# A change to a kernel

A Trainium2 kernel in raw Bass. Each change is traced through the code before it is run; then its result is given, and at the end why.

## The inputs

From the reference program:

~~~python
D_MODEL = 2048
BATCH = 1
SEQ = 256
DEPTH = 1
DEC_BATCH = 8
DEC_SEQ = 4
PAST_LEN = 1024
PAGE_SIZE = 128
HEAD_DIM = 128
N_MIX_HEADS = D_MODEL // HEAD_DIM
MEM_HEADS = 4
FOX_HEADS = (N_MIX_HEADS - MEM_HEADS) // 2
HGRN_HEADS = N_MIX_HEADS - MEM_HEADS - FOX_HEADS
FOX_W = FOX_HEADS * HEAD_DIM
HGRN_W = HGRN_HEADS * HEAD_DIM
MEM_W = MEM_HEADS * HEAD_DIM
MIX_W = FOX_W + HGRN_W + MEM_W
IN_W = 3 * FOX_W + FOX_HEADS + 4 * HGRN_W + MEM_W
MEM_TOKENS = 256
Q_BLOCK = 128
HGRN_CHUNK = 64
N_GROUPS = 4
EXPERTS_PER_GROUP = 8
N_EXPERTS = N_GROUPS * EXPERTS_PER_GROUP
EXPERT_FF = D_MODEL // 4
TOP_K = 2
MOE_BLOCK = 128
EPS = 1e-6
FOX_FORGET_BIAS = 2.0
kernel_name = 'hymba_fox_hgrn2_hier_moe_step'
~~~

The reference program's inputs, by name, type and shape:

~~~text
x_prompt: float32 [1, 256, 2048]
x_sample: float32 [8, 4, 2048]
cache_fox_k: float32 [1, 80, 128, 6, 128]
cache_fox_v: float32 [1, 80, 128, 6, 128]
cache_fox_logf: float32 [1, 80, 128, 6]
cache_mem_k: float32 [1, 8, 256, 4, 128]
cache_mem_v: float32 [1, 8, 256, 4, 128]
state_hgrn: float32 [1, 8, 6, 128, 128]
page_table: int32 [8, 8]
mem_prompt: float32 [1, 256, 2048]
g_attn_norm: float32 [1, 2048]
w_in: float32 [1, 2048, 5894]
b_fox_f: float32 [1, 6]
g_fox_q: float32 [1, 128]
g_fox_k: float32 [1, 128]
lb_logits: float32 [2, 768]
g_hgrn_out: float32 [1, 128]
g_mem_norm: float32 [1, 2048]
w_mem_kv: float32 [1, 2048, 1024]
g_mem_q: float32 [1, 128]
g_mem_k: float32 [1, 128]
w_out: float32 [1, 2048, 2048]
g_ffn_norm: float32 [1, 2048]
w_router_group: float32 [1, 2048, 4]
b_router_group: float32 [1, 4]
w_router_expert: float32 [1, 2048, 32]
b_router_expert: float32 [1, 32]
w_gate_e: float32 [1, 32, 2048, 512]
w_up_e: float32 [1, 32, 2048, 512]
w_down_e: float32 [1, 32, 512, 2048]
~~~

## The kernel

This version passes the check below. Parts that the changes do not touch are left out, as marked.

~~~python
from contextlib import ExitStack
import concourse.bass as bass
from concourse import mybir
D = 2048
P = 128
KC = D // P
SEQ = 256
NB, NL = 8, 4
NS = NB * NL
T = SEQ + NS
TILES = [(0, P), (P, P), (SEQ, NS)]
MEM = 256
HF, HG, HM = 6, 6, 4
# ... lines 14 to 16 left out
NPG, PG = 8, 128
# ... lines 18 to 26 left out
SCALE = float(P) ** -0.5
# ... lines 28 to 39 left out
def build(nc, x_prompt, x_sample, cache_fox_k, cache_fox_v, cache_fox_logf, cache_mem_k, cache_mem_v,
# ... lines 41 to 46 left out
    ALU, ACT, AX = mybir.AluOpType, mybir.ActivationFunctionType, mybir.AxisListType
# ... lines 48 to 51 left out
    w_kv_d = w_mem_kv[0].rearrange("(k p) n -> p k n", p=P)
# ... lines 53 to 65 left out
    with ctx:
# ... lines 67 to 71 left out
        ident = sb("ident", [P, P])
# ... lines 73 to 83 left out
        cols = sb("cols", [P, 65])
        eps_t = sb("eps_t", [P, 1])
        one_t = sb("one_t", [P, 1])
        lbw = sb("lbw", [P, 6, HG])
        gq = sb("gq", [P, 5])
        ssq = sb("ssq", [P, 8])
        rstd = sb("rstd", [P, 8])
        b_f = sb("b_f", [HF, 1])
        G_ATT, G_MEM, G_FFN = cols[:, 0:KC], cols[:, KC:2 * KC], cols[:, 2 * KC:3 * KC]
        g_fq, g_fk, g_hn, g_mq, g_mk = (cols[:, 48 + n:49 + n] for n in range(5))
        lb0, lb1 = cols[:, 53:59], cols[:, 59:65]
# ... lines 95 to 107 left out
        CAT = RAW + NBLK * T
        MRAW = CAT + KC * T
        MTOK = MRAW + 8 * MEM
        TOK = MTOK + 2 * 1024
        WORK = TOK + 9 * FW
# ... lines 113 to 115 left out
        junk = view(CAT, D)
        junk_dve = view(CAT + D, D)
# ... lines 118 to 120 left out
        memT = view(TOK, KC, MEM)
        ktok, vtok = (view(TOK + n * 3 * FW, 3, FW) for n in range(2))
        xT = view(WORK, KC, T)
        wslot = [view(WORK + KC * T + n * KC * 384, KC, 384) for n in range(2)]
# ... lines 125 to 204 left out
        g_ffn_r = sb("g_ffn_r", [P, KC])
# ... lines 206 to 262 left out
        lfpages = view(MTOK, PG * HF)[0:NB * NPG]
# ... lines 264 to 272 left out
        PS = ctx.enter_context(nc.psum_tensor("PS", [P, 8, 512], f32))
        consts_set = sem("consts_set")
        rows_in = sem("rows_in")
        cols_filled = sem("cols_filled")
        cols_set = sem("cols_set")
        gains_set = sem("gains_set")
        tok_in = [sem(f"tok_in{n}") for n in range(5)]
        ssq_clear = sem("ssq_clear")
        ssq_done = sem("ssq_done")
        sqrt_done = sem("sqrt_done")
        scaled = sem("scaled")
        tT_filled = sem("tT_filled")
        tT_drained = sem("tT_drained")
        w_in_slot = [sem(f"w_in_slot{n}") for n in range(2)]
        wff_in = sem("wff_in")
        blk_filled = sem("blk_filled")
        blk_drained = sem("blk_drained")
# ... lines 290 to 304 left out
        lfpages_in = sem("lfpages_in")
        lfp_filled = sem("lfp_filled")
        lfp_drained = sem("lfp_drained")
# ... lines 308 to 362 left out
        lb_diff = sem("lb_diff")
# ... lines 364 to 397 left out
        k_in = tok_in + [sem(f"k_in{n}") for n in range(5, NPG)]
# ... lines 399 to 401 left out
        kt_act = sem("kt_act")
        kt_dve = sem("kt_dve")
        q_clear = sem("q_clear")
        q_set = sem("q_set")
        d_scored = sem("d_scored")
# ... lines 407 to 412 stand in the diff
        d_oc = sem("d_oc")
        d_ot = sem("d_ot")
        d_t = sem("d_t")
        d_tc = sem("d_tc")
        d_pv = sem("d_pv")
        d_out = sem("d_out")
        dve_step = sem("dve_step")
        NORM = [(mem_tok_in[:, 0], P, 3), (mem_tok_in[:, 1], P, 4),
                (x_tok[:, 0], P, 0), (x_tok[:, 1], P, 1), (x_tok[:, 2], NS, 2)]
# ... lines 422 to 428 stand in the diff
        NORMS += [(cat[:, 6 + h, :], T, 4) for h in range(HG)]
        NB0 = len(NORMS)
        NORMS += [(raw[:, MQ + h, :], T, 2) for h in range(HM)]
        assert NN == len(NORMS) and NA == 16
        SUMS = [range(4 * q, 4 * q + 4) for q in range(4)] + [range(NA, NA + 4), range(NA + 4, NA + 6), range(NB0, NN)]
# ... lines 434 to 437 left out
        def by_token_fills(dst, b0):
            return [(dst[0:n, t, h0 * P:(h0 + m) * P], n, [raw[:, b0 + h, t0:t0 + n] for h in range(h0, h0 + m)])
                    for t, (t0, n) in enumerate(TILES) for h0, m in ((0, 4), (4, 2))]
# ... lines 441 to 458 left out
        def width(u):
            fox, h, qb = UNITS[u]
            return (qb + 1) * P if fox else MEM
# ... lines 462 to 471 left out
        def _(sp):
            for n, d in ((0, mem_tok_d[0]), (1, mem_tok_d[1])):
                sp.dma_start(NORM[n][0], d).then_inc(tok_in[n], 16)
            sp.dma_start(rows[0:16, :], g_attn_norm[0].rearrange("(k p) -> k p", p=P)).then_inc(rows_in, 16)
            sp.dma_start(rows[16:32, :], g_mem_norm[0].rearrange("(k p) -> k p", p=P)).then_inc(rows_in, 16)
            sp.dma_start(rows[32:48, :], g_ffn_norm[0].rearrange("(k p) -> k p", p=P)).then_inc(rows_in, 16)
# ... lines 478 to 488 stand in the diff
            sp.dma_start(wslot[0][:, :, 0:256], w_kv_d[:, :, 768:1024]).then_inc(w_in_slot[0], 16)
            hg0 = FF_COL + HF
            with sp.Fori(0, 3) as g:
                sp.wait_ge(blk_filled, g * 6 + 6)
                sp.dma_start(wslot[1][:, :, 0:2 * P], w_in_d[:, :, ds(g * 2 * P + hg0, 2 * P)]).then_inc(w_in_slot[1], 16)
                sp.dma_start(wslot[1][:, :, 2 * P:3 * P], w_in_d[:, :, ds(g * 2 * P + (hg0 + FW), P)]).then_inc(w_in_slot[1], 16)
                sp.wait_ge(blk_filled, g * 6 + 8)
                sp.dma_start(wslot[0][:, :, 0:P], w_in_d[:, :, ds(g * 2 * P + (hg0 + FW + P), P)]).then_inc(w_in_slot[0], 16)
                sp.dma_start(wslot[0][:, :, P:3 * P], w_in_d[:, :, ds(g * 2 * P + (hg0 + 2 * FW), 2 * P)]).then_inc(w_in_slot[0], 16)
            for half in (1, 0):
                sp.wait_ge(blk_filled, 26 - 2 * half)
                for k in (0, KC // 2):
                    sp.dma_start(wslot[half][:, k:k + KC // 2, :], w_in_d[:, k:k + KC // 2, 384 * (1 - half):384 * (2 - half)]).then_inc(w_in_slot[half], 16)
            for i in range(2):
                for half in (1, 0):
                    sp.wait_ge(blk_filled, 6 * i + 32 - 3 * half)
                    col = (i + 1) * FW + 384 * (1 - half)
                    sp.dma_start(wslot[half], w_in_d[:, :, col:col + 384]).then_inc(w_in_slot[half], 16)
            mq0, gt0 = IN_W - MW, IN_W - MW - FW
            sp.wait_ge(blk_filled, 41)
            sp.dma_start(wslot[1], w_in_d[:, :, mq0:mq0 + 384]).then_inc(w_in_slot[1], 16)
            sp.wait_ge(blk_filled, 44)
            sp.dma_start(wslot[0][:, :, 0:P], w_in_d[:, :, mq0 + 384:mq0 + 512]).then_inc(w_in_slot[0], 16)
            sp.dma_start(wslot[0][:, :, P:3 * P], w_in_d[:, :, gt0:gt0 + 2 * P]).then_inc(w_in_slot[0], 16)
            sp.wait_ge(blk_filled, 47)
            sp.dma_start(wslot[1], w_in_d[:, :, gt0 + 2 * P:gt0 + 5 * P]).then_inc(w_in_slot[1], 16)
            no = 0
            sp.wait_ge(tk_drained, NTF)
            for dst_p, dst_s, src in ((fox_k_p, fox_k_s, ktok), (fox_v_p, fox_v_s, vtok)):
                sp.dma_start(dst_p[0, 0].rearrange("(a t) h d -> t a (h d)", t=P), src[:, 0:2, :]).then_inc(out_done, 16)
                sp.dma_start(dst_s[0].rearrange("b l h d -> (b l) (h d)"), src[0:NS, 2, :]).then_inc(out_done, 16)
# ... lines 520 to 529 left out
            def load_key_page(b, g, first=False):
# ... lines 531 to 533 left out
                sp.dma_start(kpage[g], k_pages[ds(page, 1)].rearrange("g t n -> t (g n)")).then_inc(k_in[g], 16)
# ... lines 535 to 539 left out
            sp.dma_start(wslot[0][:, :, 0:P], w_in_d[:, :, gt0 + 5 * P:gt0 + 6 * P]).then_inc(w_in_slot[0], 16)
# ... lines 541 to 559 left out
            for t, (t0, n) in enumerate(TILES):
# ... lines 561 to 568 left out
            def load_unit(p, g, x):
                src = (w_gate_r, w_up_r, w_down_r)[g // 2]
                sp.dma_start(group_unit(g, x).rearrange("p (k n) -> p k n", n=src.shape[4]),
                             src[ds(p * XQ + x, 1), g % 2].rearrange("e p k n -> p (e k) n")).then_inc(group_in[g % 3], 16)
            def load_last_unit(x):
                sp.dma_start(group_unit(GROUPS - 1, x)[:, 0:D], w_down_q[(QUADS - 1) * XQ + x, 2]).then_inc(group_in[2], 16)
            def load_last_columns():
                for c in range(4):
                    cols = slice(c * 512, (c + 1) * 512)
                    for x in range(XQ):
                        sp.dma_start(group_unit(GROUPS - 1, x)[:, D + c * 512:D + (c + 1) * 512],
                                     w_down_q[(QUADS - 1) * XQ + x, 3, :, cols]).then_inc(last_in[c], 16)
# ... lines 581 to 617 left out
            def expert_loads(e, first=False):
                for c in range(2):
                    cols = slice(c * 256, (c + 1) * 256)
                    if not first:
                        sp.wait_ge(mg_filled, e * 4 + (2 * c - 2))
                    for q in range(2):
                        sp.dma_start(wg_u[c][:, 8 * q:8 * q + 8, :],
                                     w_gate_r[ds(e, 1), q, :, :, cols].rearrange("e p k n -> p (e k) n")).then_inc(unit_in[2 * c], 16)
                    if not first:
                        sp.wait_ge(mu_filled, e * 4 + (2 * c - 2))
                    for q in range(2):
                        sp.dma_start(wu_u[c][:, 8 * q:8 * q + 8, :],
                                     w_up_r[ds(e, 1), q, :, :, cols].rearrange("e p k n -> p (e k) n")).then_inc(unit_in[2 * c + 1], 16)
                for c in range(2):
                    cols = slice(c * 1024, (c + 1) * 1024)
                    if not first:
                        sp.wait_ge(md_filled, e * NPART + (6 * c - 5))
                    sp.dma_start(wd_u[c], w_down_d[ds(e, 1), :, :, cols].rearrange("e p k n -> p (e k) n")).then_inc(unit_in[4 + c], 16)
# ... lines 636 to 649 left out
        def _(pool):
            n_set = 0
            def fill(ap, v):
                nonlocal n_set
                pool.memset(ap, v).then_inc(consts_set, 1)
                n_set += 1
            def pick(ap, op, value, base, pattern, cm):
                nonlocal n_set
                pool.wait_ge(consts_set, n_set)
                pool.affine_select(out=ap, in_=ap, compare_op=op, fill=value, base=base, pattern=pattern,
                                   channel_multiplier=cm).then_inc(consts_set, 1)
                n_set += 1
            fill(ident[:, :], 0.0)
            fill(ones[:, :], 1.0)
            pick(ident[:, :], ALU.not_equal, 1.0, 0, [[-1, P]], 1)
            fill(eps_t[:, :], EPS)
            fill(one_t[:, :], 1.0)
# ... lines 667 to 690 left out
            assert n_set == N_CONSTS, n_set
            pool.dma_start(ptab[:, :], page_table.rearrange("b (g a) -> (b g) a", a=1)).then_inc(ptab_in, 16)
            pool.wait_ge(ptab_in, 16)
            pool.indirect_dma_start(out=lfpages, out_offset=None, in_=logf_d,
                                    in_offset=bass.IndirectOffsetOnAxis(ap=ptab[:, 0:1], axis=0)).then_inc(lfpages_in, 16)
            pool.wait_ge(lfp_filled, 1)
# ... lines 697 to 740 left out
                    load_values(i * 2 + (u + 2), u)
            pool.wait_ge(d_pv, NB - 1)
            load_mem_values(NB - 1)
            pool.wait_ge(wo_drained, KC)
            pool.memset(h_scaled[:, 2, :], 0.0).then_inc(consts_set, 1)
# ... lines 746 to 767 stand in the diff
                act.wait_ge(blk_filled, j + 1)
                act.activation(mraw[:, j, :], PS[:, j, 0:MEM], ACT.Copy).then_inc(blk_drained, 1)
            for n, j in enumerate(ORDER):
                act.wait_ge(blk_filled, 8 + n + 1)
                act.activation(raw[:, 6 * (n // 2) + n % 2, :], PS[:, j, 0:T], ACT.Copy).then_inc(blk_drained, 1)
            def group_prep(g, hq, hf, hi):
                act.wait_ge(blk_drained, g * 6 + 14)
# ... lines 775 to 777 left out
                act.activation(gW[0], hf, ACT.Sigmoid, scale=-1.0)
                act.activation(gV, hi, ACT.Copy).then_inc(hg_prep, 1)
            with act.Fori(0, 2) as g:
                group_prep(g, raw[:, ds(g * 2 + HQ, 2), :], raw[:, ds(g * 2 + HFG, 2), :], raw[:, ds(g * 2 + HI, 2), :])
                for n, j in enumerate(ORDER):
                    act.wait_ge(blk_filled, g * 6 + (14 + n + 1))
                    act.activation(raw[:, ds(g * 2 + (6 * (n // 2) + n % 2 + 2), 1), :], PS[:, j:j + 1, 0:T], ACT.Copy).then_inc(blk_drained, 1)
            group_prep(2, raw[:, HQ + 4:HQ + 6, :], raw[:, HFG + 4:HFG + 6, :], raw[:, HI + 4:HI + 6, :])
            for n, j in enumerate(ORDER):
                act.wait_ge(blk_filled, 26 + n + 1)
                act.activation(raw[:, FQ + n, :], PS[:, j, 0:T], ACT.Copy).then_inc(blk_drained, 1)
            def block_out(n):
                act.wait_ge(blk_filled, LAST0 + n + 1)
                act.activation(raw[:, LAST[n], :], PS[:, n % 2, 0:T], ACT.Copy).then_inc(blk_drained, 1)
            def square(n):
                src, w, g = NORMS[n]
                act.activation(sq_of[SLOT[n]][:, 0:w], src, ACT.Square).then_inc(hn_sq, 1)
            act.wait_ge(parity_set, 1)
            act.wait_ge(hg_done, 4)
            for f in range(6):
                t, c, m = f // 2, (f % 2) * 4, 4 - 2 * (f % 2)
                act.wait_ge(vt_filled, f + 1)
                src = PS[:, 6 + f % 2, 0:m * P]
                if t < 2:
                    act.activation(vpar[:, 0, t, c * P:(c + m) * P], src, ACT.Copy, scale=parity[:, 0:1])
                    act.activation(vpar[:, 1, t, c * P:(c + m) * P], src, ACT.Copy, scale=parity[:, 1:2]).then_inc(vt_drained, 1)
                else:
                    act.activation(vsam[:, c * P:(c + m) * P], src[0:NS], ACT.Copy).then_inc(vt_drained, 1)
            block_out(0)
            for h in range(HG):
# ... lines 808 to 810 left out
                act.activation(ktil[:, 0:2, :], PS[:, 2, 0:2 * P].rearrange("p (a k) -> p a k", a=2), ACT.Copy)
                act.activation(ktil[0:NS, 2, :], PS[0:NS, 2, 2 * P:3 * P], ACT.Copy).then_inc(kt2_drained, 1)
                if h < 4:
                    act.wait_ge(blk_drained, LAST0 + 1)
# ... lines 815 to 818 left out
                else:
                    act.wait_ge(blk_drained, LAST0 + 2)
# ... lines 821 to 824 left out
            def tokens_out(n):
                dst, m, srcs = TOKF[n]
                act.wait_ge(tk_filled, n + 1)
                act.activation(dst, PS[0:m, TOKB[n], 0:len(srcs) * P], ACT.Copy).then_inc(tk_drained, 1)
            def roots(q):
# ... lines 830 to 832 left out
                act.activation(hn_r[:, :], PS[:, 6, 0:T], ACT.Sqrt, bias=eps_t[:, :], scale=1.0 / P).then_inc(hn_sqrt, 1)
            def unit_step(s):
                if s < NU:
# ... lines 836 to 838 left out
                    act.activation(probs[:, s % 2, 0:width(s)], PS[:, 2 + s % 2, 0:width(s)], ACT.Exp, bias=nmax[:, s % 2:s % 2 + 1],
                                   accum_out=psum_p[:, s % 2:s % 2 + 1]).then_inc(pa_exp, 1)
                if s >= 2:
                    fox, h, qb = UNITS[s - 2]
                    act.wait_ge(pa_pv, s - 1)
                    act.activation(cat[:, h if fox else 12 + h, qb * P:(qb + 1) * P], PS[:, 5, 0:P], ACT.Copy).then_inc(pa_out, 1)
            act.wait_ge(ff_filled, 1)
            act.wait_ge(wff_in, 48)
            act.activation(ff_strips, PS[:, 2, 0:T], ACT.Copy).then_inc(ff_drained, 1)
# ... lines 848 to 851 left out
            act.wait_ge(blk_drained, LAST0 + 6)
# ... lines 853 to 855 left out
            act.activation(ffz[:, :], PS[0:HF, 3, 0:T], ACT.Identity, bias=b_f[:, :]).then_inc(ff_drained, 1)
# ... lines 857 to 860 left out
            act.activation(ffw[:, :], ffw[:, :], ACT.Exp, scale=-1.0).then_inc(lf_act, 1)
            act.wait_ge(lf_act, 2)
            act.activation(ffw[:, :], ffw[:, :], ACT.Ln, bias=one_t[0:HF, :]).then_inc(lf_act, 1)
# ... lines 864 to 866 left out
            act.activation(negc[:, :], PS[0:HF, 7, 0:SEQ], ACT.Copy, scale=-1.0).then_inc(negc_set, 1)
# ... lines 868 to 877 left out
            act.activation(after_page[:, :], PS[0:NB * HF, 4, NS:NS + NPG], ACT.Copy).then_inc(decay_set, 1)
            act.wait_ge(decay_set, 1)
            for g in range(NPG):
                act.activation(decay[:, g * PG:(g + 1) * PG], PS[0:NB * HF, 2 + g // 4, (g % 4) * P:(g % 4 + 1) * P], ACT.Identity,
                               bias=after_page[:, g:g + 1]).then_inc(decay_set, 1)
# ... lines 883 to 907 left out
            act.wait_ge(blk_drained, LAST0 + 16)
# ... lines 909 to 925 left out
            act.wait_ge(blk_drained, NFILL)
            act.activation(raw[:, HGT:HGT + HG, :], raw[:, HGT:HGT + HG, :], ACT.Silu).then_inc(sig_done, 1)
            def key_out(b, i):
                act.wait_ge(kt_filled, b * KU + (i + 1))
                dst = key_unit(i)[1]
                act.activation(dst, PS[:, key_bank(b, i), :].rearrange("p (h t) -> p h t", h=dst.shape[1]), ACT.Copy).then_inc(kt_act, 1)
            def decode_exp(b):
# ... lines 933 to 935 left out
                act.activation(dprob, PS[:, 4, 0:256 + NS], ACT.Exp, bias=nmax[:, 2:3], accum_out=psum_p[:, 2:3])
                act.activation(mprob, PS[:, 5, 0:MEM], ACT.Exp, bias=nmax[:, 3:4], accum_out=psum_p[:, 3:4]).then_inc(d_exp, 1)
            def probs_out(b):
                act.wait_ge(d_t, b + 1)
                act.activation(dprobT[:, 3:5, :], PS[:, 5, 0:MEM].rearrange("p (a r) -> p a r", r=P), ACT.Copy).then_inc(d_tc, 1)
            def outputs_out(b):
# ... lines 942 to 944 left out
                act.activation(dout, PS[:, 6:8, :].rearrange("p a b -> p (a b)")[:, 0:FW + P], ACT.Copy).then_inc(d_oc, 1)
# ... lines 946 to 957 left out
            def block_squares(n):
                act.wait_ge(h_added, 3 * n + 3)
                for t, (t0, w) in enumerate(TILES):
                    if n or t:
                        act.wait_ge(h_ssq, 3 * n + t)
                    act.activation(sq_out[0:w, :], h_tok[0:w, t, n * P:(n + 1) * P], ACT.Square,
                                   accum_out=ssq_part[0:w, t, n:n + 1]).then_inc(h_ssq, 1)
            act.wait_ge(moe_prep, 1)
            for n in range(KC):
# ... lines 967 to 969 left out
                act.activation(attnT[:, n % 2, :], PS[:, n % 2, 0:T], ACT.Copy).then_inc(wo_drained, 1)
# ... lines 971 to 975 left out
            act.activation(rstd[:, 5:8], ssq[:, 5:8], ACT.Sqrt, bias=eps_t[:, :], scale=1.0 / D).then_inc(h_rstd, 1)
            act.wait_ge(h_rstd, 3)
            def scale_rows(t, w):
                act.activation(by_half(h_scaled[0:w, t, :]), in_halves(h_tok[0:w, t, :]), ACT.Copy,
                               scale=rstd[0:w, 5 + t:6 + t]).then_inc(h_scl, 1)
            scale_rows(0, P)
            for n, (o, i) in enumerate(((rw[:, :, 0:NG], rw[:, :, 0:NG]), (rw[:, :, 60:61], rw[:, :, 60:61]))):
# ... lines 983 to 985 left out
            def pair_act(p, last=False):
# ... lines 987 to 989 left out
                act.activation(hT.rearrange("p k s -> p (k s)"), PS[:, 6, :], ACT.Copy).then_inc(pair_hT, 1)
                act.wait_ge(g_filled, p + 1)
                act.activation(gate_slot[:, :], PS[:, 7, 0:T], ACT.Copy).then_inc(g_copied, 1)
                for n in range(4) if last else (0, 2):
                    act.wait_ge(yst_filled, p * 4 + (n + 1))
                    act.activation(yslot[:, n * 512:(n + 1) * 512], PS[:, YB[n], :], ACT.Copy).then_inc(yst_act, 1)
# ... lines 996 to 1000 left out
            with act.If(n_past > 0):
                with act.Fori(0, NE) as e:
                    act.wait_ge(g_filled, e + (QUADS + 1))
                    act.activation(gbc[:, :], PS[:, 6, 0:T], ACT.Copy).then_inc(g_copied, 1)
# ... lines 1005 to 1008 left out
        @block.vector
        def _(dve):
            steps = [0]
            def step(ins):
                steps[0] += 1
# ... lines 1014 to 1034 stand in the diff
                dst, g = (memT, G_MEM) if n < 2 else (xT, G_ATT)
                t0 = (n if n < 2 else n - 2) * P
                dve.wait_ge(tT_filled, f + 1)
                dve.tensor_tensor(dst[:, c:c + m, t0:t0 + w], fill_out(f, w),
                                  g[:, c:c + m].rearrange("p (c a) -> p c a", a=1).to_broadcast([P, m, w]),
# ... lines 1040 to 1057 stand in the diff
                step(dve.tensor_tensor(lfs[:, g, :, :], lfs[:, g + 1, :, :], lfp[:, g + 1, :, :], ALU.add))
            dve.wait_ge(lb_exp, 1)
            step(dve.tensor_tensor(lbw[:, 0, :], lbw[:, 2, :], lbw[:, 3, :], ALU.add))
            step(dve.reciprocal(lbw[:, 1, :], lbw[:, 0, :]))
            dve.tensor_tensor(LB, lbw[:, 2, :], lbw[:, 1, :], ALU.mult).then_inc(lb_set, 1)
            dve.tensor_tensor(LB1, lbw[:, 3, :], lbw[:, 1, :], ALU.mult).then_inc(lb_set, 1)
            for n in range(2):
                dve.tensor_reduce(parity[:, n:n + 1], chunk_of[:, :].rearrange("p (a b) -> p b a", b=2)[:, n, :], AX.X, ALU.add)
            dve.tensor_reduce(strip_sum[:, :], ident[:, :].rearrange("p (a b) -> p b a", a=4), AX.X, ALU.add)
# ... lines 1067 to 1079 left out
            with dve.Fori(0, 3) as g:
# ... lines 1081 to 1087 left out
                lb1b = lbw[:, 5, hg].rearrange("p (h a) -> p h a", a=1).to_broadcast([P, 2, T])
                lbb = lbw[:, 4, hg].rearrange("p (h a) -> p h a", a=1).to_broadcast([P, 2, T])
                dve.wait_ge(hg_prep, g + 1)
                dve.scalar_tensor_tensor(out=gQ, in0=raw[:, ds(g * 2 + HQ, 2), :], scalar=SCALE, in1=gQ, op0=ALU.mult, op1=ALU.mult)
                dve.tensor_tensor(gW[0], gW[0], lb1b, ALU.mult)
                gstep(dve.tensor_tensor(gF, gF, lb1b, ALU.mult))
                gstep(dve.tensor_tensor(gF, gF, lbb, ALU.add))
                def add_distance(j):
# ... lines 1096 to 1100 left out
                    if j:
                        gstep(dve.tensor_tensor(pr(gO)[:, :, :, j:CH], pr(gO)[:, :, :, j:CH], pr(gTmp)[:, :, :, j:CH], ALU.add))
# ... lines 1103 to 1119 left out
                for j in range(NL):
                    o = gO if j == 0 else gTmp
                    ins = dve.tensor_tensor(sa(o)[:, :, :, j:NL], spacked(PS[:, 6, :], j), sa(gV)[:, :, :, 0:NL - j], ALU.mult)
# ... lines 1123 to 1127 left out
                    if j:
                        gstep(dve.tensor_tensor(sa(gO)[:, :, :, j:NL], sa(gO)[:, :, :, j:NL], sa(gTmp)[:, :, :, j:NL], ALU.add))
# ... lines 1130 to 1137 left out
                gstep(dve.tensor_tensor_scan(flat[0], flat[1], flat[2], 0.0, ALU.mult, ALU.add))
# ... lines 1139 to 1151 left out
            def add_inter(h):
                dve.wait_ge(oi_filled, h + 1)
                o = cat[:, 6 + h, CH:T]
                dve.tensor_tensor(o, o, PS[:, 7, CH:T], ALU.add).then_inc(o_added, 1)
            for h in range(HG):
# ... lines 1157 to 1163 left out
                for n in range(1, NCH):
                    ins = dve.scalar_tensor_tensor(out=states[:, n, :], in0=states[:, n - 1, :], scalar=decays[:, h, n:n + 1],
                                                   in1=delta(n), op0=ALU.mult, op1=ALU.add)
# ... lines 1167 to 1169 left out
                dve.wait_ge(os_filled, h + 1)
                ststep(dve.tensor_tensor(s_in[h % 2], s_in[h % 2], decays[:, h, NCH:NCH + NB].rearrange("p (b a) -> p b a", a=1)
                                         .to_broadcast([P, NB, P]), ALU.mult))
                for c in range(2):
                    sn = s_in[h % 2][:, 4 * c:4 * c + 4, :]
                    dve.wait_ge(ds_filled, 3 * h + 2 + c)
# ... lines 1176 to 1182 stand in the diff
            def heads_scaled(q):
                dve.wait_ge(hn_rows, q + 1)
                for a, n in enumerate(SPREAD[q]):
                    src, w, g = NORMS[n]
                    dve.scalar_tensor_tensor(out=src, in0=src, scalar=gq[:, g:g + 1], in1=PS[:, (2 if q < 4 else 6) + a, 0:w],
                                             op0=ALU.mult, op1=ALU.mult).then_inc(hn_done, 1)
            def unit_step(s):
# ... lines 1190 to 1196 left out
                if s < NU:
# ... lines 1198 to 1201 left out
                    if fox:
                        o = PS[:, 2 + s % 2, qb * P:(qb + 1) * P]
                        step(dve.tensor_tensor(o, o, causal[:, :], ALU.add))
                    dve.tensor_reduce(nmax[:, s % 2:s % 2 + 1], PS[:, 2 + s % 2, 0:width(s)], AX.X, ALU.max, negate=True).then_inc(pa_max, 1)
                    dve.wait_ge(pa_exp, s + 1)
                    step(dve.reciprocal(psum_p[:, s % 2:s % 2 + 1], psum_p[:, s % 2:s % 2 + 1]))
# ... lines 1208 to 1212 left out
            dve.scalar_tensor_tensor(out=lfT[:, :], in0=ffz[:, :], scalar=0.0, in1=ffw[:, :],
                                     op0=ALU.min, op1=ALU.subtract).then_inc(lf_done, 1)
            dve.wait_ge(lft_filled, 1)
            step(dve.tensor_copy(lftok[:, 0:2, :], PS[:, 7, 0:2 * HF].rearrange("p (t h) -> p t h", h=HF)))
# ... lines 1217 to 1254 left out
            def decode_max(b):
                dve.wait_ge(d_scored, b + 1)
                dve.tensor_reduce(part_max[:, :], PS[:, 4, 0:256 + NS], AX.X, ALU.max, negate=True).then_inc(d_max, 1)
                dve.tensor_reduce(nmax[:, 3:4], PS[:, 5, 0:MEM], AX.X, ALU.max, negate=True).then_inc(d_max, 1)
            def strips_max(b):
                dve.wait_ge(d_row, b + 2)
                dve.tensor_reduce(row_min[:, :].rearrange("p (a r) -> p a r", a=4),
                                  PS[0:1, 5, 256:384].rearrange("p (a j r) -> p a r j", a=1, j=4).to_broadcast([1, 4, 32, 4]), AX.X, ALU.min).then_inc(d_row_min, 1)
# ... lines 1263 to 1314 left out
            for n in range(KC):
                dve.wait_ge(at_filled, n + 1)
                for t, (t0, w) in enumerate(TILES):
                    o = h_tok[0:w, t, n * P:(n + 1) * P]
                    dve.tensor_tensor(o, o, PS[0:w, 2 + n % 2, t * P:(t + 1) * P], ALU.add).then_inc(h_added, 1)
# ... lines 1320 to 1328 left out
            dve.tensor_reduce(ssq[:, 5:8], ssq_part[:, :, :], AX.X, ALU.add).then_inc(h_rstd, 1)
            dve.wait_ge(h_rstd, 2)
            dve.reciprocal(rstd[:, 5:8], rstd[:, 5:8]).then_inc(h_rstd, 1)
            dve.wait_ge(h_rstd, 3)
            dve.wait_ge(lg_filled, KC + 1)
            for t, (t0, w) in enumerate(TILES):
                ins = dve.scalar_tensor_tensor(out=logits[0:w, t, :], in0=PS[0:w, 7, 64 + t * 64:64 + t * 64 + NG + NE],
# ... lines 1336 to 1356 left out
            dve.tensor_tensor(ge, gl, bc(gm, NG), ALU.subtract).then_inc(rt_sub, 1)
# ... lines 1358 to 1363 left out
            dve.tensor_tensor(dd, m2, m1, ALU.subtract).then_inc(rt_sub, 1)
            for n, o in enumerate((o1, o2)):
                c = choice[:, :, n, :].rearrange("p t (g e) -> p t g e", g=NG)
                for g in range(NG):
                    ins = dve.tensor_tensor(c[:, :, g, :], o, bc(g1[:, :, g:g + 1], EPG), ALU.mult)
            step(ins)
            dve.tensor_tensor(chosen, choice[:, :, 0, :], choice[:, :, 1, :], ALU.add).then_inc(moe_prep, 1)
            step(dve.memset(slot_of[:, :, :], 0.0))
            dve.wait_ge(consts_set, N_CONSTS + 1)
            dve.tensor_scalar(by_half(h_scaled[0:NS, 2, :]), in_halves(h_tok[0:NS, 2, :]), rstd[0:NS, 7:8], None, ALU.mult).then_inc(h_scl, 1)
# ... lines 1374 to 1376 left out
            for t, (t0, w) in enumerate(TILES):
                ins = dve.tensor_tensor(slot_of[0:w, t, :], chosen[0:w, t, :], PS[0:w, 5, t * NE:(t + 1) * NE], ALU.mult)
            ins.then_inc(slots_set, 1)
            dve.wait_ge(slots_set, 1)
            def gate_values():
# ... lines 1382 to 1386 left out
                step(dve.tensor_tensor(gb, ga, dd, ALU.mult))
                step(dve.tensor_tensor(c1g, choice[:, :, 0, :], bc(ga, NE), ALU.mult))
                step(dve.tensor_tensor(rw[:, :, 0:NE], choice[:, :, 1, :], bc(gb, NE), ALU.mult))
                for t, (t0, w) in enumerate(TILES):
                    ins = dve.tensor_tensor(gates[0:w, t, :], c1g[0:w, t, :], rw[0:w, t, 0:NE], ALU.add)
                ins.then_inc(gates_set, 1)
                dve.wait_ge(gates_set, 1)
            def pick_pair(p):
                for t in range(3):
                    ins = dve.tensor_tensor(pick_tok[:, t, :, :], iota1.rearrange("p (a s) -> p a s", a=1).to_broadcast([P, XQ, SLOTS]),
# ... lines 1397 to 1399 left out
            def gathered_out(p, parts=range(4)):
                for c in parts:
                    dve.wait_ge(xg_filled, p * 4 + (c + 1))
                    dve.tensor_tensor(xgT[:, 4 * c:4 * c + 4, :], PS[:, 2 + c, :].rearrange("p (c s) -> p c s", s=P),
                                      g_ffn_r[:, 4 * c:4 * c + 4].rearrange("p (c a) -> p c a", a=1).to_broadcast([P, 4, P]),
                                      ALU.mult).then_inc(xg_drained, 1)
            def pair_dve(p, first=False, last=False):
# ... lines 1407 to 1409 left out
                for t in range(3):
                    ins = dve.tensor_tensor(pick_gate[:, t, :, :], pick_tok[:, t, :, :],
# ... lines 1412 to 1424 left out
                for n, (t, c) in enumerate(LAST_PARTS if last else PARTS):
# ... lines 1426 to 1428 left out
                    dve.tensor_tensor(o, o, PS[0:w, 2 + n % 4, :], ALU.add).then_inc(part_added, 1)
            pick_pair(0)
            gate_values()
            step(dve.tensor_scalar(over, slot_of, float(SLOTS), None, ALU.is_gt))
            step(dve.tensor_reduce(n_over[:, 0:1], over.rearrange("p t e -> p (t e)"), AX.X, ALU.add))
# ... lines 1434 to 1444 left out
            with dve.If(n_past > 0):
                dve.wait_ge(part_added, QUADS * NPART)
                for f in range(HT_FILLS):
# ... lines 1448 to 1450 left out
                    dve.tensor_tensor(g_xnT[:, c:c + m, t0:t0 + w], ht_out(f),
                                      g_ffn_r[:, c:c + m].rearrange("p (c a) -> p c a", a=1).to_broadcast([P, m, w]),
                                      ALU.mult).then_inc(ht_drained, 1)
                for n, s in enumerate((hs_done, md_filled)):
                    dve.memset(rw[:, :, n:n + 1], 0.0).then_inc(s, 1)
                with dve.Fori(0, NE) as e:
# ... lines 1457 to 1466 left out
                    for n, (u, t, c) in enumerate(GPARTS):
                        w = TILES[t][1]
                        o = h_tok[0:w, t, u * 1024 + c * 512:u * 1024 + (c + 1) * 512]
                        dve.wait_ge(md_filled, e * NPART + (n + 2))
                        dve.tensor_tensor(o, o, PS[0:w, 4 + n % 2, :], ALU.add).then_inc(part_added, 1)
        @block.tensor
        def _(pe):
# ... lines 1474 to 1490 stand in the diff
                    last = pe.matmul(PS[0:m, bank, 0:w], wt[:, k, c:c + m], rhs[:, k, :], start=(k == 0), stop=(k == KC - 1))
# ... lines 1492 to 1515 stand in the diff
                pe.wait_ge(w_in_slot[half], 64 - 16 * half)
                for n in range(3):
                    project(3 * half + n, T, xT, wslot[half], n * P)
            def intra(g, j):
                pe.wait_ge(qw_ready, g * CH + min(j + 1, CH))
                pe.wait_ge(intra_used, g * 17 + max(j, 1))
                rhs = gQW[j % 2].rearrange("p h t -> p (h t)")[:, 0:2 * NCH * (CH - j)] if j < CH else gS
                pe.matmul(PS[:, 6 + j % 2, 0:rhs.shape[1]], ones[:, :], rhs, start=True, stop=True).then_inc(intra_filled, 1)
            with pe.Fori(0, 3) as g:
                for half in (1, 0):
                    pe.wait_ge(w_in_slot[half], g * 32 + (96 - 16 * half))
                    for n in range(3):
                        b = ORDER.index(3 * half + n)
                        pe.wait_ge(blk_drained, g * 6 + (8 + b + 1))
                        def between(k, b=b):
                            at = ({7: 0, 10: 1, 13: 2} if b == 1 else {3: 0, 7: 1, 11: 2, 13: 3}).get(k)
                            if b and at is not None and (at < 3 or b >= 4):
                                intra(g, 3 * (b - 1) + max(b - 4, 0) + at)
                        project(3 * half + n, T, xT, wslot[half], n * P, between=between)
            def values_by_token(f):
# ... lines 1536 to 1539 left out
                for a in range(m):
                    last = pe.transpose(PS[0:w, 6 + f % 2, a * P:(a + 1) * P], raw[:, HI + c + a, t0:t0 + w], ident[:, :])
                last.then_inc(vt_filled, 1)
            def keys_by_token(h):
                if h:
                    pe.wait_ge(ds_used, 3 * (h - 1) + 1)
                for t, (t0, w) in enumerate(TILES):
                    last = pe.transpose(PS[0:w, 2, t * P:(t + 1) * P], raw[:, HFG + h, t0:t0 + w], ident[:, :])
# ... lines 1548 to 1578 left out
            def forget_strips():
                pe.wait_ge(wff_in, 48)
# ... lines 1581 to 1597 left out
            def roots_spread(q):
# ... lines 1599 to 1603 left out
                for a, n in enumerate(SPREAD[q]):
                    j, r, w = STRIP[n], ROW[n], NORMS[n][1]
                    strip_j = slice(32 * j, 32 * j + 32)
                    last = pe.matmul(PS[:, (2 if q < 4 else 6) + a, 0:w], ident[strip_j, 32 * j + r:32 * j + r + 1].to_broadcast([32, P]),
# ... lines 1608 to 1610 left out
            def tokens_out(n):
# ... lines 1612 to 1618 left out
                if n == 6:
                    pe.wait_ge(blk_drained, LAST0 + 12)
# ... lines 1621 to 1647 left out
            def unit_step(s):
                if s < NU:
# ... lines 1650 to 1660 left out
                    if fox:
                        last = pe.matmul(o, ident[0:HF, h:h + 1].to_broadcast([HF, P]), negc[:, 0:width(s)], start=False, stop=True)
                    last.then_inc(pa_scored, 1)
                if 1 <= s <= NU:
# ... lines 1665 to 1668 left out
                    for a in range(width(u) // P):
                        last = pe.transpose(PS[:, 4, a * P:(a + 1) * P], probs[:, u % 2, a * P:(a + 1) * P], ident[:, :])
# ... lines 1671 to 1740 left out
            def last_block(n):
                def between(k):
                    if n < 8:
                        states_between(n, k)
                    elif n < 12:
                        norms_between(n, k)
                    else:
                        units_between(n, k)
                pe.wait_ge(blk_drained, LAST0 + max(n - 1, 0))
                slot = 1 - n // 3 % 2
                if n % 3 == 0:
                    loads = (160, 176, 176, 192, 192, 224, 208, 240)[n // 3]
                    pe.wait_ge(w_in_slot[slot], loads)
                project(n % 2, T, xT, wslot[slot], n % 3 * P, between=between)
            for n in range(NLAST):
                last_block(n)
            pe.wait_ge(blk_drained, NFILL)
            pe.wait_ge(hn_done, NN)
            pe.wait_ge(pa_out, NU)
# ... lines 1760 to 1766 stand in the diff
                    pe.wait_ge((kt_act, kt_dve)[i % 2], b * (KU // 2) + (i // 2 - 1))
                for a in range(4):
                    if len(pages) == 1:
                        src = kpage[pages[0]][:, a * P:(a + 1) * P]
                    elif pages:
                        src = kpage[pages[a % 2]][:, (4 + a // 2) * P:(5 + a // 2) * P]
                    else:
                        h = 2 * (i - 12) + a // 2
                        src = mk_in[:, a % 2, h * P:(h + 1) * P]
                    last = pe.transpose(PS[:, key_bank(b, i), a * P:(a + 1) * P], src, ident[:, :])
# ... lines 1777 to 1779 left out
            def decode_scores(b):
# ... lines 1781 to 1801 left out
                for j in range(HM):
                    last = pe.matmul(PS[strip(j), 5, 0:MEM], q_mem[:, j, :], mkeysT[:, j, :], start=True, stop=True)
                last.then_inc(d_scored, 1)
            def max_row(b):
                pe.wait_ge(d_max, 3 * b + 2)
                pe.transpose(PS[0:1, 5, 256:384], part_max[:, :], ident[:, :]).then_inc(d_row, 1)
# ... lines 1808 to 1811 left out
            def probs_in(b):
                pe.wait_ge(d_exp, b + 1)
                pe.matmul(PS[:, 4, 385:386], same_row, psum_p[:, 2:3], start=True, stop=True)
                for a in range(2):
                    pe.transpose(PS[:, 4, a * P:(a + 1) * P], dprob[:, a * P:(a + 1) * P], ident[:, :])
                pe.transpose(PS[0:NS, 4, 256:384], dprob[:, 256:256 + NS], ident[:, :])
                for a in range(2):
                    last = pe.transpose(PS[:, 5, a * P:(a + 1) * P], mprob[:, a * P:(a + 1) * P], ident[:, :])
                last.then_inc(d_t, 1)
            def decode_values(b):
# ... lines 1822 to 1826 left out
                for a in range(2):
                    for n, (c, w) in enumerate(((0, 512), (512, 256))):
# ... lines 1829 to 1831 left out
                for j, (n, c, w) in enumerate(((0, 0, 256), (0, 256, 256), (1, 512, 128), (1, 640, 128))):
# ... lines 1833 to 1933 left out
            def pair_pe(p, first=False, last_pair=False):
# ... lines 1935 to 1969 left out
                for k in range(FB):
                    if last_pair and k >= 2:
                        src = hS[:, k * P:(k + 1) * P]
                    else:
                        src = hS[:, :].rearrange("p (q f k) -> p q k f", q=2, k=2)[:, k // 2, k % 2, :]
# ... lines 1975 to 2054 left out
N_CONSTS = 29
# ... lines 2056 to 2079 left out
~~~

## The check

Each version is built for the chip and then run in the instruction-level simulator with its race detector on. The run must end, and the outputs must be finite and agree with the reference within bounds. A version can fail by a data race, a semaphore race, a deadlock, NaN or inf, wrong values, a read of memory that it has not written, or a refusal by the build. The simulator fills memory that was never written with NaN and refuses most reads of bytes that still belong to an earlier tile. The race detector takes semaphore waits and drains, with what follows from them, as order. Queue order serves between TensorE's matmuls and transposes, except in the row-tile case below; on another engine it does not order a compute instruction's write after an earlier compute instruction's read, whatever the distance. It also counts as data races, when nothing orders them, two engines on one PSUM bank and 32-partition quadrant, reads included; two matmuls from different row tiles of one tiling mode into one bank and quadrant; and two Pool instructions in which different Q7 cores both read or both write the same 16 partitions, the cores being counted from each operand's start partition. A wait on an engine's compute instruction covers its earlier compute instructions. Most reads of SBUF or PSUM bytes last written under another tensor's name are refused, padding included.

## Change 1, to the kernel above

~~~diff
--- before.py
+++ after.py
@@ -407,6 +407,8 @@
         v_in, V_IN0 = (v_loaded, s_loaded[0]), (0, 16 * HG // 2)
         mv_loaded, MV0 = s_loaded[1], 16 * HG // 2
         d_row, d_row_min, d_spread = lb_diff, lb_exp, ssq_clear
+        mem1_rcp = gains_set
+        kv_first_in = k_in[5]
         d_max = sem("d_max")
         d_exp = sem("d_exp")
         d_rcp = sem("d_rcp")
@@ -422,7 +424,8 @@
         FILLS = [(n, c, 4) for n in range(4) for c in range(0, KC, 4)] + [(4, 0, KC)]
         def fill_out(f, w):
             n, c, m = FILLS[f]
-            return PS[:, f % 8, :].rearrange("p (c t) -> p c t", c=m)[:, :, 0:w]
+            bank = f if f < 8 else 3 + (f - 8) % 5
+            return PS[:, bank, :].rearrange("p (c t) -> p c t", c=m)[:, :, 0:w]
         NORMS = [(raw[:, FQ + h, :], T, 0) for h in range(HF)] + [(raw[:, FK + h, :], T, 1) for h in range(2)] + \
                 [(mraw[:, h, :], MEM, 3) for h in range(HM)] + [(raw[:, FK + h, :], T, 1) for h in range(2, HF)]
         NA = len(NORMS)
@@ -478,11 +481,12 @@
             for n, g in enumerate((g_fox_q, g_fox_k, g_hgrn_out, g_mem_q, g_mem_k)):
                 sp.dma_start(rows[48 + n:49 + n, :], g).then_inc(rows_in, 16)
             sp.dma_start(rows[53:65, :], lb_logits.rearrange("l (h p) -> (l h) p", p=P)).then_inc(rows_in, 16)
-            sp.dma_start(wslot[0], w_kv_d[:, :, 0:384]).then_inc(w_in_slot[0], 16)
-            sp.dma_start(g_ffn_r[:, :].rearrange("p (q k) -> p q k", q=2), g_ffn_norm[0].rearrange("(q p k) -> p q k", q=2, p=P)).then_inc(wff_in, 16)
+            for k, landed in ((0, kv_first_in), (KC // 2, w_in_slot[0])):
+                sp.dma_start(wslot[0][:, k:k + KC // 2, :], w_kv_d[:, k:k + KC // 2, 0:384]).then_inc(landed, 16)
             for n in range(3):
                 sp.dma_start(NORM[2 + n][0][0:NORM[2 + n][1]], x_tok_d[n]).then_inc(tok_in[2 + n], 16)
             sp.dma_start(wslot[1], w_kv_d[:, :, 384:768]).then_inc(w_in_slot[1], 16)
+            sp.dma_start(g_ffn_r[:, :].rearrange("p (q k) -> p q k", q=2), g_ffn_norm[0].rearrange("(q p k) -> p q k", q=2, p=P)).then_inc(wff_in, 16)
             sp.dma_start(b_f[:, :], b_fox_f.rearrange("a h -> h a")).then_inc(wff_in, 16)
             sp.dma_start(w_ff, w_in_d[:, :, FF_COL:FF_COL + HF]).then_inc(wff_in, 16)
             sp.wait_ge(blk_filled, 3)
@@ -746,22 +750,18 @@
         @block.scalar
         def _(act):
             act.wait_ge(consts_set, 5)
+            act.activation(rstd[:, 7:8], one_t[:, :], ACT.Sqrt)
             act.wait_ge(ssq_clear, 1)
-            for group in ((0, 1), (2, 3, 4)):
-                for n in group:
-                    src, m, c = NORM[n]
-                    if n == 1:
-                        continue
-                    if n == 2:
-                        act.wait_ge(consts_set, N_CONSTS)
-                    act.wait_ge(tok_in[n], 16)
-                    if n:
-                        act.wait_ge(ssq_done, n)
-                    act.activation(junk[0:m, :], src[0:m], ACT.Square, accum_out=ssq[0:m, c:c + 1]).then_inc(ssq_done, 1)
-                for n in group:
-                    src, m, c = NORM[n]
-                    act.wait_ge(ssq_done, n + 1)
-                    act.activation(rstd[0:m, c:c + 1], ssq[0:m, c:c + 1], ACT.Sqrt, bias=eps_t[0:m, :], scale=1.0 / D).then_inc(sqrt_done, 1)
+            for n, (src, m, c) in enumerate(NORM):
+                if n == 2:
+                    act.wait_ge(consts_set, N_CONSTS)
+                act.wait_ge(tok_in[n], 16)
+                act.activation(junk[0:m, :], src[0:m], ACT.Square, accum_out=ssq[0:m, c:c + 1]).then_inc(ssq_done, 1)
+                act.wait_ge(ssq_done, n + 1)
+                act.activation(rstd[0:m, c:c + 1], ssq[0:m, c:c + 1], ACT.Sqrt, bias=eps_t[0:m, :], scale=1.0 / D).then_inc(sqrt_done, 1)
+                if n == 1:
+                    act.wait_ge(mem1_rcp, 1)
+                    act.activation(src, src, ACT.Copy, scale=rstd[:, c:c + 1]).then_inc(scaled, 1)
             act.wait_ge(lb_diff, 1)
             act.activation(lbw[:, 2:4, :], lbw[:, 0:2, :], ACT.Exp).then_inc(lb_exp, 1)
             for j in range(8):
@@ -1014,21 +1014,6 @@
                 ins.then_inc(dve_step, 1)
                 dve.wait_ge(dve_step, steps[0])
             dve.memset(ssq[:, :], 1.0).then_inc(ssq_clear, 1)
-            dve.wait_ge(tok_in[1], 16)
-            step(dve.tensor_tensor(junk_dve[:, :], NORM[1][0], NORM[1][0], ALU.mult))
-            dve.wait_ge(ssq_done, 1)
-            dve.tensor_reduce(ssq[:, 4:5], junk_dve[:, :], AX.X, ALU.add).then_inc(ssq_done, 1)
-            dve.wait_ge(cols_filled, 1)
-            dve.tensor_copy(cols[:, :], PS[:, 7, 0:65]).then_inc(cols_set, 1)
-            dve.wait_ge(cols_set, 1)
-            dve.tensor_scalar(gq[:, 0:1], g_fq, SCALE, None, ALU.mult).then_inc(gains_set, 1)
-            dve.tensor_scalar(gq[:, 2:3], g_mq, SCALE, None, ALU.mult).then_inc(gains_set, 1)
-            dve.tensor_copy(gq[:, 1:2], g_fk).then_inc(gains_set, 1)
-            dve.tensor_copy(gq[:, 3:4], g_mk).then_inc(gains_set, 1)
-            dve.tensor_copy(gq[:, 4:5], g_hn).then_inc(gains_set, 1)
-            step(dve.tensor_tensor(lbw[:, 2, :], lb0, lb1, ALU.max))
-            dve.tensor_tensor(lbw[:, 0, :], lb0, lbw[:, 2, :], ALU.subtract)
-            dve.tensor_tensor(lbw[:, 1, :], lb1, lbw[:, 2, :], ALU.subtract).then_inc(lb_diff, 1)
             def drain(f):
                 n, c, m = FILLS[f]
                 w = NORM[n][1]
@@ -1040,18 +1025,32 @@
                                   ALU.mult).then_inc(tT_drained, 1)
             for n, (src, m, c) in enumerate(NORM):
                 dve.wait_ge(sqrt_done, n + 1)
-                step(dve.reciprocal(rstd[0:m, c:c + 1], rstd[0:m, c:c + 1]))
-                dve.tensor_scalar(src[0:m], src[0:m], rstd[0:m, c:c + 1], None, ALU.mult).then_inc(scaled, 1)
                 if n == 1:
+                    dve.reciprocal(rstd[:, c:c + 1], rstd[:, c:c + 1]).then_inc(mem1_rcp, 1)
                     for f in range(8):
                         drain(f)
+                else:
+                    step(dve.reciprocal(rstd[0:m, c:c + 1], rstd[0:m, c:c + 1]))
+                    dve.tensor_scalar(src[0:m], src[0:m], rstd[0:m, c:c + 1], None, ALU.mult).then_inc(scaled, 1)
+                if n == 0:
+                    dve.wait_ge(cols_filled, 1)
+                    dve.tensor_copy(cols[:, :], PS[:, 7, 0:65]).then_inc(cols_set, 1)
+                    dve.wait_ge(cols_set, 1)
                 if n >= 3:
                     for f in range(4 * n - 4, 4 * n):
                         drain(f)
             drain(16)
+            dve.tensor_scalar(gq[:, 0:1], g_fq, SCALE, None, ALU.mult).then_inc(gains_set, 1)
+            dve.tensor_scalar(gq[:, 2:3], g_mq, SCALE, None, ALU.mult).then_inc(gains_set, 1)
+            dve.tensor_copy(gq[:, 1:2], g_fk).then_inc(gains_set, 1)
+            dve.tensor_copy(gq[:, 3:4], g_mk).then_inc(gains_set, 1)
+            dve.tensor_copy(gq[:, 4:5], g_hn).then_inc(gains_set, 1)
+            step(dve.tensor_tensor(lbw[:, 2, :], lb0, lb1, ALU.max))
+            dve.tensor_tensor(lbw[:, 0, :], lb0, lbw[:, 2, :], ALU.subtract)
+            dve.tensor_tensor(lbw[:, 1, :], lb1, lbw[:, 2, :], ALU.subtract).then_inc(lb_diff, 1)
             dve.wait_ge(lfp_filled, 1)
             dve.tensor_copy(lfp[:, :, :, :].rearrange("p g b h -> p h b g"),
-                            PS[:, 6, 0:HF * 64].rearrange("p (h b g) -> p h b g", h=HF, b=NB)).then_inc(lfp_drained, 1)
+                            PS[:, 7, 0:HF * 64].rearrange("p (h b g) -> p h b g", h=HF, b=NB)).then_inc(lfp_drained, 1)
             dve.wait_ge(lfp_drained, 1)
             step(dve.memset(lfs[:, NPG - 1, :, :], 0.0))
             for g in range(NPG - 2, -1, -1):
@@ -1176,7 +1175,7 @@
                     dve.tensor_tensor(sn, sn, PS[:, 6, :].rearrange("p (b v) -> p b v", b=4), ALU.add).then_inc(ds_used, 1)
             add_inter(HG - 1)
             dve.memset(psum_p[:, :], 0.0).then_inc(lfs_done, 1)
-            dve.wait_ge(gains_set, 5)
+            dve.wait_ge(gains_set, 6)
             def reciprocals(q):
                 dve.wait_ge(hn_sqrt, q + 1)
                 dve.reciprocal(hn_r[:, :], hn_r[:, :]).then_inc(hn_rcp, 1)
@@ -1474,17 +1473,19 @@
             pe.wait_ge(consts_set, N_CONSTS)
             pe.wait_ge(rows_in, 144)
             pe.transpose(PS[:, 7, 0:65], rows[:, :], ident[0:65, 0:65]).then_inc(cols_filled, 1)
-            pe.wait_ge(cols_set, 1)
             def tokens_transposed(f):
                 n, c, m = FILLS[f]
                 src, w, _ = NORM[n]
                 pe.wait_ge(scaled, n + 1)
-                if f >= 8:
-                    pe.wait_ge(tT_drained, f - 7)
+                if f >= 13:
+                    pe.wait_ge(tT_drained, f - 4)
                 for a in range(m):
                     last = pe.transpose(fill_out(f, w)[:, a, :], src[0:w, (c + a) * P:(c + a + 1) * P], ident[0:w, 0:w])
                 last.then_inc(tT_filled, 1)
-            for f in range(8):
+            for f in range(4):
+                tokens_transposed(f)
+            pe.wait_ge(cols_set, 1)
+            for f in range(4, 8):
                 tokens_transposed(f)
             def project(bank, w, rhs, wt, c, m=P, between=None):
                 for k in range(KC):
@@ -1492,24 +1493,39 @@
                     if between is not None and k < KC - 1:
                         between(k)
                 last.then_inc(blk_filled, 1)
+            def pages_transposed():
+                pe.wait_ge(lfpages_in, 16)
+                pe.wait_ge(tT_drained, 13)
+                pages_h = lfpages.rearrange("g (t h) -> g h t", h=HF)
+                for h in range(HF):
+                    last = pe.transpose(PS[:, 7, h * 64:(h + 1) * 64], pages_h[:, h, :], ident[0:64, 0:64])
+                last.then_inc(lfp_filled, 1)
+            def tokens_between(j, k):
+                if j == 0:
+                    if k == 7:
+                        pe.wait_ge(w_in_slot[0], 16)
+                    if k % 4 == 3:
+                        pe.wait_ge(tT_drained, 5 + (k + 1) // 4)
+                if j == 1 and k in (3, 6, 9, 12):
+                    tokens_transposed(7 + k // 3)
+                if j == 2 and k in (2, 5, 8, 11, 13):
+                    tokens_transposed(12 + k // 3)
+                if j == 3 and k == 8:
+                    pages_transposed()
             def project_memory(j):
-                if j % 3 == 0:
-                    pe.wait_ge(w_in_slot[(j // 3) % 2], 16 * (1 + j // 6))
-                project(j, MEM, memT, wslot[(j // 3) % 2], (j % 3) * P)
-            pe.wait_ge(tT_drained, 8)
-            for j in range(3):
-                project_memory(j)
-            pe.wait_ge(blk_drained, 3)
-            for f in range(8, len(FILLS)):
-                tokens_transposed(f)
-            pe.wait_ge(tT_drained, 17)
-            pe.wait_ge(lfpages_in, 16)
-            pages_h = lfpages.rearrange("g (t h) -> g h t", h=HF)
-            for h in range(HF):
-                last = pe.transpose(PS[:, 6, h * 64:(h + 1) * 64], pages_h[:, h, :], ident[0:64, 0:64])
-            last.then_inc(lfp_filled, 1)
-            pe.wait_ge(lfp_drained, 1)
-            for j in range(3, 8):
+                if j == 0:
+                    pe.wait_ge(kv_first_in, 16)
+                    pe.wait_ge(tT_drained, 5)
+                if j == 3:
+                    pe.wait_ge(w_in_slot[1], 16)
+                if j == 6:
+                    pe.wait_ge(w_in_slot[0], 32)
+                if 3 <= j < 7:
+                    pe.wait_ge(tT_drained, 11 + j)
+                if j == 7:
+                    pe.wait_ge(lfp_drained, 1)
+                project(j, MEM, memT, wslot[(j // 3) % 2], (j % 3) * P, between=lambda k: tokens_between(j, k))
+            for j in range(8):
                 project_memory(j)
             pe.wait_ge(blk_drained, 8)
             for half in (1, 0):
@@ -1760,7 +1776,7 @@
             def key_in(b, i):
                 pages = key_unit(i)[0]
                 for g in pages:
-                    pe.wait_ge(k_in[g], b * 16 + (32 if g < 5 else 16))
+                    pe.wait_ge(k_in[g], b * 16 + (32 if g < 6 else 16))
                 if not pages:
                     pe.wait_ge(mk_loaded, b * 16 + 16)
                 if b or i >= 4:
~~~

### Trace

**Step 1. The diff in order.**
- Aliases: `mem1_rcp = gains_set` and `kv_first_in = k_in[5]`.
- `fill_out`: fills 0..7 keep banks 0..7, and fills 8..16 take `3 + (f - 8) % 5`, which is 3,4,5,6,7,3,4,5,6.
- SP: the first `wslot[0]` load splits into k 0..7 (`kv_first_in`) and k 8..15 (`w_in_slot[0]`). The `g_ffn_r` load moves later.
- ACT: a new Sqrt writes `rstd[:, 7:8]`. One loop over NORM replaces the groups, and ACT scales tile 1 in place.
- DVE: the junk square is gone. The cols copy moves after n=0, and gains and lb work move after `drain(16)`. The page copy reads bank 7, and the gains wait becomes 6.
- PE: fills 0..3 come before the `cols_set` wait. Fills 8..16 and the pages run inside memory projections. Waits are renumbered.
- `key_in`: pages below 6 now wait for 32.

**Step 2. Does the split weight load keep its counts?**
The first half posts 16 on `k_in[5]` and the second posts 16 on `w_in_slot[0]`, so the latter still totals 16 before the 768:1024 load. PE waits for `kv_first_in` 16 before k=0. At k=7, `between` waits for `w_in_slot[0]` 16 before k=8. j=3 waits for slot 1 at 16, and j=6 waits for slot 0 at 32, fed after `blk_filled` 3. By then all three readers of slot 0 are done. Later thresholds such as `64 - 16 * half` see unchanged totals.

`k_in[5]` carries 16 extra, so page 5 at b=0 needs 32, and `g < 6` supplies that. SP issues page loads after `tk_drained` NTF, long after PE's wait for 16. The two DMAs are never in flight together, so no partial count mixes. The page guards in lines 531-539 are left out.

**Step 3. The new ACT Sqrt.**
`consts_set` 5 covers ident, ones, the pick, `eps_t` and `one_t`, so `one_t` is written. Column 7 of `rstd` is outside NORM's columns 0..4. The next printed writer is ACT's `rstd[:, 5:8]`, after many waits on ACT's own increments (`ssq_done` first). This closes.

**Step 4. Tile statistics on ACT.**
For n=0, ACT waits for `tok_in[0]`, squares into junk, `ssq_done` becomes 1 and is waited for, and then Sqrt gives `sqrt_done` 1. Each later n waits for its own square before the next one, so the reuse of junk is ordered by semaphore. The `ssq` memset is covered by `ssq_clear`. The removed DVE wait on `tok_in[1]` served the removed multiply and DVE's in-place scaling of tile 1, which ACT now does. DVE now touches a tile after `sqrt_done`, which follows ACT's `tok_in` wait.

**Step 5. Tile 1 scaled in place by ACT.**
Is the write ordered after ACT's own earlier read? `act.wait_ge(ssq_done, 2)` waits for that Square's completion, so yes. Is the scale fresh? DVE waits for `sqrt_done` 2, the reciprocal raises `gains_set` to 1, and ACT waits for 1. The Trainium skill says a same-engine pointer-scalar read after write needs a semaphore; here the reader is another engine and has one. A per-partition `scale` on ACT is a legal pointer operand.

**Step 6. Can `gains_set` 1 or `scaled` be met by the wrong increment?**
Increments 2..6 of `gains_set` follow `drain(16)`, beyond `sqrt_done` 3, which ACT posts after its wait for 1. The final wait of 6 equals 1+5. No other gains wait is printed.

For `scaled`, DVE posts 1 at n=0. ACT posts 2 after `mem1_rcp`, which covers DVE's earlier instructions. DVE posts 3 only after drains 0..7, and drain 4 needs fill 4, which waits for `scaled` 2. The sequence is strict.

**Step 7. Start order and cycles.**
PE waits for 29 constants and `rows_in` 144 (nine DMAs), transposes cols into bank 7, then runs fills 0..3 in banks 0..3. DVE posts `scaled` 1 and then waits for `cols_filled`, already issued before fill 0. It copies bank 7 and posts `cols_set`. PE waits for that before fills 4..7, so fill 7 meets a free bank 7. DVE's drains read `G_MEM` after its own `cols_set` wait. ACT's wait on `mem1_rcp` depends only on this chain. No cycle appears.

**Step 8. Projection 0 reading memT while it is still being written.**
Chunks k 0..3 need fills 0 and 4, and `tT_drained` 5 gives both. After k=3 the wait is 6, after k=7 it is 7, and after k=11 it is 8, matching fills 5, 6 and 7. Bank 0 was drained at count 1.

**Step 9. Do fills 8..12, with no drained wait, overwrite live banks?**
They use banks 3..7, last used by fills 3..7. The count-8 wait at j=0, k=11 precedes j=1. In j=1, k=3,6,9,12 give fills 8,9,10,11. In j=2, k=2,5,8,11,13 give 12,13,14,15,16. Every fill is produced once, in order.

Fill 13 waits for 9 (fill 8, bank 3), fill 14 for 10, fill 15 for 11 and fill 16 for 12 (fill 11, bank 6). Open accumulation banks are 1 and 2, never a fill's bank. A transpose's clear is limited to its own bank, so partial sums survive.

**Step 10. Could fills and drains deadlock?**
Fills 8..11 need `scaled` 3, posted at DVE n=2 after drain 7. Fills 12..15 need `scaled` 4, posted at n=3 before drains 8..11. Fill 13's wait for 9 is met by drain 8, whose fill is already issued. Fill 16 needs `scaled` 5, posted at n=4 after drains 8..11, with count 12 reached. Drains 12..15 and 16 follow. All advance.

**Step 11. Projections 3..7 and the pages.**
j=3 waits for 14 (fill 13, bank 3), j=4 for 15, j=5 for 16, and j=6 for 17 (fill 16, bank 6). Pages go to bank 7 at j=3, k=8, after `lfpages_in` and count 13 (fill 12 drained). DVE copies from bank 7, matching the new target, columns 0:384 all written. j=7 waits for `lfp_drained`. The K=32, K=64 and K=128 writers of banks 6 and 7 are separated by drains, so no row-tile conflict arises.

**Step 12. The removed `blk_drained` 3 wait and the later lb work.**
Each memory projection has its own bank, and neither fills 8..16 nor the pages now go to a bank that a projection has already filled, so PE need not wait for ACT's copies. ACT waits for `lb_diff`, which DVE posts after drain 16, whose fill is in j=2. PE reaches it without ACT's copies. `blk_drained` 8 still guards the next phase.

**Step 13. Pool after `lfp_filled`.**
That signal formerly implied `tT_drained` 17; now it implies 14, with all fills complete since PE finished fill 16 earlier. The x tokens have therefore been read. Lines 697-740, where Pool goes on, are mostly left out, so any further reliance cannot be checked. `wff_in` still totals 48 at both printed waits.

**Step 14. Weighing.**
No fault follows from the printed lines. The riskiest new accesses are fills 8..12 overwriting banks 3..7 without their own waits, closed by `pe.wait_ge(tT_drained, 5 + (k + 1) // 4)` reaching 8 at k=11. The residual risk is left-out users of the aliased semaphores or of `lfp_filled`. The forecast is a pass.

Verdict before the run: it passes the check (chance of passing: 89 in 100).

### Result

The version passed the check. It also gave the right result on a Trainium2 chip.

## Why change 1 passed

A near version failed with a semaphore race:

~~~text
SemaphoreRace: PE (I-4336) waits for semaphore $116 w_in_slot0 >= 16, which can be met by SP (I-63) (incremented it to 16) and also by SP (I-64) (incremented it to 32): on hardware the wait may pass after either.
~~~

From that version to this one (the hunks that bear on the fault; 3 others are left out):

~~~diff
--- before.py
+++ after.py
@@ -409,4 +409,5 @@
         d_row, d_row_min, d_spread = lb_diff, lb_exp, ssq_clear
         mem1_rcp = gains_set
+        kv_first_in = k_in[5]
         d_max = sem("d_max")
         d_exp = sem("d_exp")
@@ -481,6 +482,6 @@
                 sp.dma_start(rows[48 + n:49 + n, :], g).then_inc(rows_in, 16)
             sp.dma_start(rows[53:65, :], lb_logits.rearrange("l (h p) -> (l h) p", p=P)).then_inc(rows_in, 16)
-            for k in (0, KC // 2):
-                sp.dma_start(wslot[0][:, k:k + KC // 2, :], w_kv_d[:, k:k + KC // 2, 0:384]).then_inc(w_in_slot[0], 16)
+            for k, landed in ((0, kv_first_in), (KC // 2, w_in_slot[0])):
+                sp.dma_start(wslot[0][:, k:k + KC // 2, :], w_kv_d[:, k:k + KC // 2, 0:384]).then_inc(landed, 16)
             for n in range(3):
                 sp.dma_start(NORM[2 + n][0][0:NORM[2 + n][1]], x_tok_d[n]).then_inc(tok_in[2 + n], 16)
@@ -1503,5 +1504,5 @@
                 if j == 0:
                     if k == 7:
-                        pe.wait_ge(w_in_slot[0], 32)
+                        pe.wait_ge(w_in_slot[0], 16)
                     if k % 4 == 3:
                         pe.wait_ge(tT_drained, 5 + (k + 1) // 4)
@@ -1514,10 +1515,10 @@
             def project_memory(j):
                 if j == 0:
-                    pe.wait_ge(w_in_slot[0], 16)
+                    pe.wait_ge(kv_first_in, 16)
                     pe.wait_ge(tT_drained, 5)
                 if j == 3:
                     pe.wait_ge(w_in_slot[1], 16)
                 if j == 6:
-                    pe.wait_ge(w_in_slot[0], 48)
+                    pe.wait_ge(w_in_slot[0], 32)
                 if 3 <= j < 7:
                     pe.wait_ge(tT_drained, 11 + j)
@@ -1776,5 +1777,5 @@
                 pages = key_unit(i)[0]
                 for g in pages:
-                    pe.wait_ge(k_in[g], b * 16 + (32 if g < 5 else 16))
+                    pe.wait_ge(k_in[g], b * 16 + (32 if g < 6 else 16))
                 if not pages:
                     pe.wait_ge(mk_loaded, b * 16 + 16)
~~~

The easiest place to break is the split load of `wslot[0]`. SP issues both halves back to back, and projection 0 starts on the first half alone. In the near version both halves incremented `w_in_slot[0]`, and PE waited for 16 before k=0. Its message says that this wait "can be met by SP (I-63)" and "also by SP (I-64)". The message names no operands, but it gives the counts 16 and 32, and in the near version the first two increments of `w_in_slot[0]` come from the two halves.

The Trainium skill's DMA page gives the rule. Transfers finish independently on up to 16 engines, and two in flight on one semaphore can reach a threshold before the first has fully landed. A 16 could therefore leave k 0..7 stale.

This version pairs k=0 with `kv_first_in` and `KC // 2` with `w_in_slot[0]`. PE runs `pe.wait_ge(kv_first_in, 16)` before k=0 and `pe.wait_ge(w_in_slot[0], 16)` after k=7. Each count has one source.

`kv_first_in = k_in[5]` lies outside `tok_in`, which holds five semaphores. Page 5 then adds its own 16 after `sp.wait_ge(tk_drained, NTF)`, and `key_in` expects 32 through `g < 6`. The third slot-0 load follows `sp.wait_ge(blk_filled, 3)`, after PE's wait for 16, so that wait cannot be met by it.

The trace in hindsight. The forecast was right. Step 2 decided it: it gave the halves separate semaphores, placed the two PE waits at k=0 and after k=7, and recounted 32 for page 5. It did not ask what sharing `w_in_slot[0]` would have done, and step 14 named fills 8..12 as the riskiest access instead. Their closure also recounts: `tT_drained` reaches 8 at k=11 of projection 0. Steps 2 and 13 left doubts on unprinted lines, the page guards and Pool's work after `lfp_filled`; the simulator pass settles them for the checker, and the chip run gave the right result.

To carry over. When one load is split so that compute can start on the first part, check that no other part in flight with it increments the semaphore its wait counts, and recount every later wait on a semaphore that is borrowed for it.
